# A change to a kernel

A Trainium2 kernel in raw Bass. Each change is traced through the code before it is run; then its result is given, and at the end why.

## The inputs

From the reference program:

~~~python
D_MODEL = 1024
BATCH = 1
SEQ = 1024
DEPTH = 2
N_EVEN = (DEPTH + 1) // 2
N_ODD = DEPTH // 2
HEAD_DIM = 64
ATTN_HEADS = D_MODEL // (2 * HEAD_DIM)
ATTN_KV_HEADS = max(1, ATTN_HEADS // 4)
WINDOW = 128
ATTN_BLOCK = 128
SSM_D_INNER = D_MODEL // 2
SSM_HEAD_DIM = 64
SSM_HEADS = SSM_D_INNER // SSM_HEAD_DIM
SSM_GROUPS = 2
SSM_D_STATE = 128
SSM_CONV = 4
SSM_CHUNK = 128
SSM_CONV_CH = SSM_D_INNER + 2 * SSM_GROUPS * SSM_D_STATE
Q_COLS = ATTN_HEADS * HEAD_DIM
KV_COLS = ATTN_KV_HEADS * HEAD_DIM
MIX_WIDTH = Q_COLS + SSM_D_INNER
IN_COLS = Q_COLS + 2 * KV_COLS + SSM_D_INNER + SSM_CONV_CH + SSM_HEADS
CONV_CH = D_MODEL
CONV_KERNEL = 31
MOE_GROUPS = 4
MOE_EXPERTS_PER_GROUP = 8
MOE_EXPERTS = MOE_GROUPS * MOE_EXPERTS_PER_GROUP
MOE_TOP_K = 2
EXPERT_FF = D_MODEL // 2
MOE_BLOCK = 128
RMS_EPS = 1e-6
LN_EPS = 1e-5
kernel_name = 'hybrid_swa_ssd_conformer_hmoe'
~~~

The reference program's inputs, by name, type and shape:

~~~text
x: float32 [1, 1024, 1024]
mix_norm_g: float32 [1, 1024]
w_in: float32 [1, 1024, 2312]
q_norm_g: float32 [1, 64]
k_norm_g: float32 [1, 64]
attn_sinks: float32 [1, 8]
ssm_conv_w: float32 [1, 4, 1024]
ssm_conv_b: float32 [1, 1024]
ssm_dt_bias: float32 [1, 8]
ssm_a_log: float32 [1, 8]
ssm_d: float32 [1, 8]
ssm_out_norm_g: float32 [1, 512]
w_out: float32 [1, 1024, 1024]
conv_norm_g: float32 [1, 1024]
conv_w_pw1: float32 [1, 1024, 2048]
conv_b_pw1: float32 [1, 2048]
conv_w_dw: float32 [1, 31, 1024]
conv_b_dw: float32 [1, 1024]
conv_ln_g: float32 [1, 1024]
conv_ln_b: float32 [1, 1024]
conv_w_pw2: float32 [1, 1024, 1024]
conv_b_pw2: float32 [1, 1024]
moe_norm_g: float32 [2, 1024]
moe_w_group: float32 [2, 1024, 4]
moe_b_group: float32 [2, 4]
moe_w_expert: float32 [2, 1024, 32]
moe_b_expert: float32 [2, 4, 8]
moe_w_gate_up: float32 [2, 32, 1024, 1024]
moe_w_down: float32 [2, 32, 512, 1024]
~~~

## The kernel

This version passes the check below. Parts that the changes do not touch are left out, as marked.

~~~python
from contextlib import ExitStack
import math
import numpy as np
import concourse.bass as bass
import concourse.mybir as mybir
from concourse.alu_op_type import AluOpType as ALU
F32 = mybir.dt.float32
I32 = mybir.dt.int32
BF16 = mybir.dt.bfloat16
ACT = mybir.ActivationFunctionType
AX = mybir.AxisListType
P = 128
D = 1024
T = 1024
NT = T // P
KD = D // P
DH = 64
# ... lines 18 to 26 left out
TAPS = 31
HALO = TAPS - 1
CT = D // P
NG, EG = 4, 8
# ... lines 31 to 33 left out
NR = NG + NE
# ... lines 35 to 43 left out
LOGITS_EARLY = (0, 3)
# ... lines 45 to 54 left out
    def __init__(self, eng, sem, per=None):
        self.eng, self.sem, self.per, self.base, self.n = eng, sem, per, 0, 0
# ... lines 57 to 59 left out
        self.base, self.n = turn * self.per, 0
# ... lines 61 to 95 left out
            self.ident = sb("ident", [P, P])
# ... lines 97 to 99 left out
            self.ps = ctx.enter_context(nc.psum_tensor("ps", [P, 8, 512], F32))
# ... lines 101 to 108 left out
            self.w_router = [sb("w_router", [P, KD, NR])] * 2
# ... lines 110 to 112 left out
            self.m_ss, self.m_rstd = sb("m_ss", [P, NT]), sb("m_rstd", [P, NT])
            self.early_gu = sb("early_gu", [P, CT * (HALO + T)])
            self.early_wd = sb("early_wd", [P, KF * D])
            self.c_rows = sb("c_rows", [P, D // 2])
# ... lines 117 to 130 left out
def load_router(k, sp, n):
    I = k.i
# ... lines 133 to 139 left out
def mixer(k):
    nc, x, ident, upper, ones, mhalf, ps = k.nc, k.x, k.ident, k.upper, k.ones, k.mhalf, k.ps
    I = k.i
    G_IN, CONV_B, CONV_W, G_SSM, G_QK, ROWS = 0, 1, 2, 6, 7, 8
    with ExitStack() as ctx:
        sb = lambda name, shape, dt=F32: ctx.enter_context(nc.sbuf_tensor(name, shape, dt))
        sem = semaphores(nc, ctx)
# ... lines 147 to 150 left out
        par = sb("m_par", [P, KD, ROWS])
# ... lines 152 to 157 left out
        rstd = sb("rstd", [P, NT])
        hn = sb("hn", [P, D])
        hT = hn[:, :].rearrange("p (k t) -> p k t", k=KD)
# ... lines 161 to 202 left out
        yT = sb("m_yT", [P, KD, P])
# ... lines 204 to 217 left out
        pv_out, y_out, yT_ready, x_added = sem("pv_out"), sem("y_out"), sem("yT_ready"), sem("x_added")
# ... lines 219 to 229 left out
        tile_squared, tile_rstd = sem("tile_squared"), sem("tile_rstd")
# ... lines 231 to 476 left out
        def _(dve):
            def normalise(c, p):
                dve.tensor_scalar(hn[:, :].unsqueeze(1), x[:, at(c), :], rstd[:, at(c)], None, ALU.mult).then_inc(hn_ready, 1)
            def hT_evacuate(c, p):
                dve.wait_ge(hn_turned, c + 1)
                for half in range(2):
                    dve.tensor_tensor(hT[:, 4 * half:4 * half + 4, :], ps[:, TR + half, :].rearrange("p (k t) -> p k t", k=4),
                                      par[:, 4 * half:4 * half + 4, G_IN:G_IN + 1].to_broadcast([P, 4, P]), ALU.mult).then_inc(hT_ready, 1)
# ... lines 485 to 495 left out
            def convolve(c, p, half):
                dve.wait_ge(x0_out if half == 0 else x1_out, c + 1)
                tiles = range(4 * half, 4 * half + 4)
                for j in range(SCONV):
                    for t in tiles:
                        src, w = cb[:, t, j:j + P], par[:, t, CONV_W + j:CONV_W + j + 1]
                        if j == 0:
                            ins = dve.tensor_scalar(cv[:, t, :], src, w, par[:, t, CONV_B:CONV_B + 1], ALU.mult, ALU.add)
                        else:
                            ins = dve.scalar_tensor_tensor(out=cv[:, t, :], in0=src, scalar=w, in1=cv[:, t, :], op0=ALU.mult, op1=ALU.add)
                        ins.then_inc(conv_done, 1)
                    if j < SCONV - 1:
                        dve.wait_ge(conv_done, 32 * c + 16 * half + 4 * (j + 1))
# ... lines 509 to 556 left out
            def add_to_x(c):
                for half, bank in enumerate(out_banks(c)):
                    dve.wait_ge(o_done, 2 * c + half + 1)
                    dve.tensor_tensor(x[:, at(c), 512 * half:512 * half + 512], ps[:, bank:bank + 1, :],
                                      x[:, at(c), 512 * half:512 * half + 512], ALU.add).then_inc(x_added, 1)
# ... lines 562 to 803 left out
def moe(k, layer):
    nc, x, ident, upper, ones, mhalf, ps, I = k.nc, k.x, k.ident, k.upper, k.ones, k.mhalf, k.ps, k.i
    PAD = 1 << 16
    EARLY = LOGITS_EARLY[layer]
    w_router, b_router, g_moe, gates = k.w_router[layer], k.b_router[layer], k.g_moe[layer], k.gates
# ... lines 809 to 814 left out
    with ExitStack() as ctx:
        sb = lambda name, shape, dt=F32: ctx.enter_context(nc.sbuf_tensor(f"{name}{layer}", shape, dt))
        sem = semaphores(nc, ctx, str(layer))
# ... lines 818 to 837 left out
        ss, rstd = k.m_ss, k.m_rstd
# ... lines 839 to 856 left out
        M = early([P, 2, NT, NE], 1)
# ... lines 858 to 909 left out
        zeroed = sem("zeroed")
# ... lines 911 to 926 left out
        GATE, UP, DOWN = 2, 3, 4
# ... lines 928 to 1117 left out
        def _(pe):
# ... lines 1119 to 1124 left out
            def route(i):
                pe.wait_ge(x_copied, 2 * (i - EARLY) + 2)
                for j in range(KD):
                    mm = pe.matmul(ps[:, LOGITS, i * NR:(i + 1) * NR], xT[:, i % 2, j, :], w_router[:, j, :], start=(j == 0), stop=(j == KD - 1))
                mm.then_inc(routed, 1)
# ... lines 1130 to 1222 left out
        def _(dve):
# ... lines 1224 to 1252 left out
            for j in range(2):
# ... lines 1254 to 1258 left out
                ins = tt(M[:, j, :, :].rearrange("p i (g e) -> p i g e", g=NG), go[:].unsqueeze(3).to_broadcast([P, NT, NG, EG]),
                         met[:].unsqueeze(2).to_broadcast([P, NT, NG, EG]), ALU.mult)
                if j == 0:
                    ins.then_inc(dve_link, 1)
# ... lines 1263 to 1268 left out
            tt(ex[:], top[1][:], top[0][:], ALU.subtract).then_inc(ex_in, 1)
# ... lines 1270 to 1276 left out
            dve.wait_ge(dve_link, link.base + link.n)
# ... lines 1278 to 1281 left out
            for j in range(2):
                tt(R[:, NT * j:NT * j + NT, :], pos_row[:, :].unsqueeze(1).to_broadcast([P, NT, P]),
                   rank_sel[:, NT * j:NT * j + NT].unsqueeze(2).to_broadcast([P, NT, P]), ALU.is_equal).then_inc(rows_ready, 1)
# ... lines 1285 to 1298 left out
            for half in range(2):
                dve.tensor_copy(tabT_rows[:].rearrange("p b (g h t) -> p h b g t", h=2, t=TB // 2)[:, half, :, :, :],
                                ps[:, TABLE, half * P // 2:(half + 1) * P // 2].rearrange("p (b t) -> p b t", t=TB // 2).unsqueeze(2)
                                .to_broadcast([P, P // TB, 4, TB // 2])).then_inc(tab_ready, 1)
# ... lines 1303 to 1311 left out
            link(tt(cmp[:], eid[:, :].unsqueeze(2).to_broadcast([P, NE, NE]), place[:, :].unsqueeze(1).to_broadcast([P, NE, NE]), ALU.is_equal))
            dve.wait_ge(spread, 2)
            row_index(ps[:, TOTALS, FIXED:NE], FIXED, NE)
            link(tt(cmp[:], cmp[:], eid[:, :].unsqueeze(1).to_broadcast([P, NE, NE]), ALU.mult))
# ... lines 1316 to 1320 left out
            def xT_evacuate(p, tokens, out):
                for half in range(2):
                    tt(xT[:, p, 4 * half:4 * half + 4, 0:tokens], ps[:, TRN + half, :].rearrange("p (k t) -> p k t", k=4)[:, :, 0:tokens],
                       g_exp[:, 4 * half:4 * half + 4].unsqueeze(2).to_broadcast([P, 4, tokens]), ALU.mult).then_inc(out, 1)
# ... lines 1325 to 1344 left out
            def count_overflow():
# ... lines 1346 to 1352 left out
                link(tt(excess[:], counts, cap_e[:], ALU.subtract))
                link(ts(extra[:], excess[:], 0.0, None, ALU.is_gt))
                for j in range(1, T // P):
                    link(stt(out=extra[:], in0=excess[:], scalar=float(j * P), in1=extra[:], op0=ALU.is_gt, op1=ALU.add))
            def place_overflow():
                link(dve.tensor_tensor_scan(incl[:], one_row[:], extra[:], 0.0, ALU.mult, ALU.add))
                link(dve.tensor_copy(n_over[:], incl[:, NE - 1:NE]))
                link(tt(cmp[:], incl[:].unsqueeze(1).to_broadcast([P, MAX_OVER, NE]), eid[:].unsqueeze(2).to_broadcast([P, MAX_OVER, NE]), ALU.is_le))
# ... lines 1361 to 1363 left out
                link(tt(shift[:], incl[:], extra[:], ALU.subtract))
                link(stt(out=shift[:], in0=shift[:], scalar=float(P), in1=cap_e[:], op0=ALU.mult, op1=ALU.subtract))
# ... lines 1366 to 1389 left out
            def over(j):
                dve.wait_ge(o_idx, j * 16 + 16)
                ts(over_h[:], over_slot[:], float(T), float(-T), ALU.is_ge, ALU.mult).then_inc(o_index, 1)
# ... lines 1393 to 1406 left out
C_GAIN, C_BA, C_BG, C_BDW, C_LNG, C_LNB, C_ROWS = TAPS, TAPS + 1, TAPS + 2, TAPS + 3, TAPS + 4, TAPS + 5, TAPS + 6
def load_conformer_rows(k, sp):
    I = k.i
    for at0, name, n in ((0, "conv_w_dw", TAPS), (C_GAIN, "conv_norm_g", 1), (C_BA, "conv_b_pw1", 2),
                         (C_BDW, "conv_b_dw", 1), (C_LNG, "conv_ln_g", 1), (C_LNB, "conv_ln_b", 1)):
        src = I[name][0] if n == TAPS else I[name].rearrange("a (n d) -> (a n) d", d=D)
        for half in range(2):
# ... lines 1414 to 1482 stand in the diff
        def _(sp):
# ... lines 1484 to 1504 stand in the diff
            def turn_x(i):
                pe.wait_ge(scale_ready, i + 1)
                if i >= 2:
                    pe.wait_ge(hT_low, i - 1)
                    pe.wait_ge(hT_high, 4 * (i - 1))
                for j in range(KD):
# ... lines 1511 to 1544 stand in the diff
                    mm = pe.transpose(ps[:, TURN1 + j // 4, (j % 4) * P:(j % 4 + 1) * P], conv[:, j, i * P:(i + 1) * P], ident[:])
                mm.then_inc(turned1, 1)
            def turn_back(i):
# ... lines 1548 to 1570 stand in the diff
            pe.wait_ge(hT_low, HT)
            pe.wait_ge(hT_high, 4 * HT)
            project_gate(0)
# ... lines 1574 to 1637 stand in the diff
            def square(i):
                act.wait_ge(x_sum, 2 * i + 2)
                if i:
                    act.wait_ge(squared, i)
                act.activation(junk, x[:, i, :], ACT.Square, accum_out=ss[:, i:i + 1]).then_inc(squared, 1)
            def spread(i):
# ... lines 1644 to 1677 stand in the diff
                    act.wait_ge(turned2, i - 1)
                un = un_of(i)
                for half in range(2):
                    act.activation(un[:, 2 * half:2 * half + 2, :], ps[:, TURN1 + half, :].rearrange("p (a t) -> p a t", a=2), ACT.Identity,
                                   bias=nb[:, i:i + 1], scale=rs[:, i:i + 1]).then_inc(un_ready, 1)
            def silu(i):
                act.wait_ge(turned2, i + 1)
                if i >= 2:
                    act.wait_ge(pw2_done, 2 * i - 2)
                yT = yT_of(i)
# ... lines 1688 to 1737 stand in the diff
                pool.tensor_tensor(rstd[:, i:i + 1], ss[:, i:i + 1], mhalf[:, 0:1], ALU.pow).then_inc(rstd_ready, 1)
            pool.wait_ge(turned, NT)
            for i in range(NT):
                pool.dma_start(x[:, i, :], I["conv_b_pw2"][0, :].partition_broadcast(P), accum_op=ALU.add).then_inc(biased, 16)
            def layer_norm_row(i):
                pool.wait_ge(mv_ready, i + 1)
                link(pool.tensor_scalar(rs[:, i:i + 1], mv[:, i, 1:2], LN_EPS, None, ALU.add))
# ... lines 1745 to 1765 stand in the diff
            pool.tensor_tensor(k.m_rstd[:, 0:SQUARED_EARLY], k.m_ss[:, 0:SQUARED_EARLY], mhalf[:, 0:SQUARED_EARLY], ALU.pow).then_inc(tile_rstd, 1)
        @block.vector
        def _(dve):
            def combine(i):
                dve.wait_ge(y_loaded[i], 32)
                for j, rows_of in enumerate((y0, y1)):
                    if j:
                        dve.wait_ge(x_sum, 2 * i + 1)
                    dve.scalar_tensor_tensor(out=x[:, i, :], in0=rows_of[:, i, :], scalar=k.gates[:, j, i:i + 1], in1=x[:, i, :],
# ... lines 1775 to 1788 stand in the diff
                    dve.bn_stats(stats[:, i, half, :], ps[:, TURN1 + half, :]).then_inc(stats_ready, 1)
                dve.wait_ge(stats_ready, 2 * i + 2)
                dve.bn_aggr(mv[:, i, :], stats[:, i, :, :]).then_inc(mv_ready, 1)
# ... lines 1792 to 1854 stand in the diff
          "moe_norm_g", "moe_w_group", "moe_b_group", "moe_w_expert", "moe_b_expert", "moe_w_gate_up",
          "moe_w_down"]
def kernel(**inputs):
# ... lines 1858 to 1865 left out
    out = nc.dram_tensor("out", (1, T, D), F32, kind="ExternalOutput").ap()
# ... lines 1867 to 1869 left out
~~~

## The check

Each version is built for the chip and then run in the instruction-level simulator with its race detector on. The run must end, and the outputs must be finite and agree with the reference within bounds. A version can fail by a data race, a semaphore race, a deadlock, NaN or inf, wrong values, a read of memory that it has not written, or a refusal by the build. The simulator fills memory that was never written with NaN and refuses most reads of bytes that still belong to an earlier tile. The race detector takes semaphore waits and drains, with what follows from them, as order. Queue order serves between TensorE's matmuls and transposes, except in the row-tile case below; on another engine it does not order a compute instruction's write after an earlier compute instruction's read, whatever the distance. It also counts as data races, when nothing orders them, two engines on one PSUM bank and 32-partition quadrant, reads included; two matmuls from different row tiles of one tiling mode into one bank and quadrant; and two Pool instructions in which different Q7 cores both read or both write the same 16 partitions, the cores being counted from each operand's start partition. A wait on an engine's compute instruction covers its earlier compute instructions. Most reads of SBUF or PSUM bytes last written under another tensor's name are refused, padding included.

## Change 1, to the kernel above

~~~diff
--- before.py
+++ after.py
@@ -1414,69 +1414,81 @@
             sp.dma_start(k.c_rows[C_ROWS * half + at0:C_ROWS * half + at0 + n, :], src[:, D // 2 * half:D // 2 * half + D // 2]).then_inc(k.rows_loaded, 16)
 def conformer(k):
     nc, x, ident, mhalf, ps, I = k.nc, k.x, k.ident, k.mhalf, k.ps, k.i
-    PE_TAPS = (4, 2)
-    PE_TAPS_ADDED = (4, 1)
-    ADDED = 3
     HALF = T // 2
     HT = NT // 2
-    UNITS = 2 * CT
-    added_units = [unit for unit in range(UNITS) if unit % CT != CT - 1]
-    pe_taps = lambda unit: (PE_TAPS_ADDED if unit in added_units else PE_TAPS)[unit // CT]
-    added_taps = lambda unit: ADDED if unit in added_units else 0
-    dve_taps = lambda unit: TAPS - pe_taps(unit) - added_taps(unit)
-    added_before = lambda unit, p: sum(ADDED for n, u in enumerate(added_units) if n % 2 == p and u < unit)
-    steps_to = lambda unit: sum(dve_taps(n) + 1 for n in range(unit))
+    HS = 15
+    STREAM = T // 2
+    PAIRS = 16
+    SPLIT = (0, 1, CT - 1)
+    UNIT_AT = ([(0, 0), (1, 0)] + [(c, h) for c in range(2, CT - 1) for h in range(2)]
+               + [(CT - 1, 0), (CT - 1, 1), (0, 1), (1, 1)])
+    UNITS = len(UNIT_AT)
+    PIECES = ([(0, 0, STREAM // 2), (1, 0, STREAM // 2)] + [(c, 0, STREAM) for c in range(2, CT - 1)]
+              + [(CT - 1, 0, STREAM // 2), (CT - 1, STREAM // 2, STREAM), (0, STREAM // 2, STREAM), (1, STREAM // 2, STREAM)])
+    FIRST_HALF_PIECES = CT
+    NP = len(PIECES)
+    ADDED_OF = {n: 4 if PIECES[n][2] - PIECES[n][1] == STREAM else 3 for n in range(NP) if n not in (FIRST_HALF_PIECES - 1, NP - 1)}
+    ADDED = max(ADDED_OF.values())
+    added_taps = lambda n: ADDED_OF.get(n, 0)
+    added_pieces = sorted(ADDED_OF)
+    added_before = lambda n: sum(added_taps(m) for m in range(n))
+    units_for = lambda n: 1 + max(i for i, (c, h) in enumerate(UNIT_AT) if c == PIECES[n][0] and STREAM // 2 * h < PIECES[n][2])
+    steps = lambda n: 2 + PAIRS + 1 + (PAIRS - 1 - added_taps(n) - 1) + (PAIRS - added_taps(n) - 1)
+    steps_to = lambda n: sum(steps(m) for m in range(n))
+    visit_of = [sum(UNIT_AT[i][0] != UNIT_AT[i - 1][0] for i in range(1, n + 1)) for n in range(UNITS)]
+    VISITS = visit_of[-1] + 1
+    channels_of = [UNIT_AT[visit_of.index(v)][0] for v in range(VISITS)]
+    units_to = [max(n for n in range(UNITS) if visit_of[n] == v) + 1 for v in range(VISITS)]
     with ExitStack() as ctx:
         sb = lambda name, shape, dt=F32: ctx.enter_context(nc.sbuf_tensor(name, shape, dt))
         sem = semaphores(nc, ctx)
         w_pw2 = sb("w_pw2", [P, KD, D])
         conv = sb("conv", [P, CT, T])
         hT = sb("c_hT", [P, KD, T])
-        u = k.early_gu[:, :].rearrange("p (c t) -> p c t", c=CT)
+        u = k.early_gu[:, 0:2 * CT * (HS + STREAM)].rearrange("p (s c t) -> p s c t", s=2, c=CT)
         wa, wg = (k.early_wd[:, 2 * KD * P * n:2 * KD * P * (n + 1)].rearrange("p (a k n) -> p a k n", a=2, k=KD) for n in range(2))
         par = sb("par", [P, CT, C_ROWS])
+        gs = sb("gs", [P, CT, PAIRS])
         ss, rstd = sb("c_ss", [P, NT]), sb("c_rstd", [P, NT])
         sig = sb("sig", [P, 2, HALF])
-        diag = sb("diag", [P, 2, max(PE_TAPS), P])
-        prod = sb("prod", [P, 2, ADDED, HALF])
-        acc = sb("acc", [P, 2, HALF])
+        prod = sb("prod", [P, ADDED, T])
+        acc = sb("acc", [P, 2, STREAM])
+        dd = sb("dd", [P, 2, HS + STREAM])
         stats, mv = sb("stats", [P, NT, 2, 6]), sb("mv", [P, NT, 2])
         rs, nb = sb("rs", [P, NT]), sb("nb", [P, NT])
-        scale = prod[:, 0, 0, 0:2 * P].rearrange("p (a t) -> p a t", a=2)
+        scale = prod[:, 0, 0:2 * P].rearrange("p (a t) -> p a t", a=2)
         y0, y1 = conv, w_pw2
         y_rows = k.ybuf.rearrange("(j p n) d -> j p n d", j=2, n=NT)
         tile_squared, tile_rstd = sem("c_tile_squared"), sem("c_tile_rstd")
         un_of = lambda i: hT[:, 4 * (i % 2):4 * (i % 2) + 4, 256:512]
         yT_of = lambda i: hT[:, :, P * (i % 2):P * (i % 2) + P]
+        by_stream = lambda ap: ap.rearrange("p (s t) -> p s t", s=2)
+        in_turn = lambda ap: ap.rearrange("p (t s) -> p s t", s=2)
+        hT_tile = lambda j, i: by_stream(hT[:, j, HALF * (i // HT):HALF * (i // HT) + HALF])[:, :, P // 2 * (i % HT):P // 2 * (i % HT) + P // 2]
         rows_turned, par_ready, x_sum, squared, rstd_ready, scale_ready = (sem(n) for n in (
             "rows_turned", "par_ready", "c_x_sum", "c_squared", "c_rstd_ready", "c_scale_ready"))
         y_loaded = [sem(f"c_y_loaded{i}_") for i in range(NT)]
         turned, hT_low, hT_high, pool_link = sem("c_turned"), sem("hT_low"), sem("hT_high"), sem("c_pool_link")
         w_loaded = [sem("w_loaded0_"), sem("w_loaded1_")]
-        pw2_loaded, zeroed = sem("pw2_loaded"), sem("c_zeroed")
+        pw2_loaded, zeroed, gs_ready = sem("pw2_loaded"), sem("c_zeroed"), sem("gs_ready")
         gate_done, lin_done, sig_ready, gated = sem("gate_done"), sem("lin_done"), sem("sig_ready"), sem("gated")
-        tapped, diag_ready, pe_tapped, conv_ready = sem("tapped"), sem("diag_ready"), sem("pe_tapped"), sem("conv_ready")
-        prod_ready, added = sem("prod_ready"), [sem("added0_"), sem("added1_")]
+        tapped, conv_ready = sem("tapped"), sem("conv_ready")
+        prod_ready, added = sem("prod_ready"), sem("added")
         turned1, stats_ready, mv_ready, nb_ready = sem("turned1"), sem("stats_ready"), sem("mv_ready"), sem("nb_ready")
         un_ready, biased, turned2, yT_ready, pw2_done, x_added = (sem(n) for n in (
             "un_ready", "biased", "turned2", "c_yT_ready", "pw2_done", "c_x_added"))
         r_scaled, r_turned, r_copied, r_done, r_kept = sem("r_scaled"), sem("r_turned"), sem("r_copied"), sem("r_done"), sem("r_kept")
         EARLY = LOGITS_EARLY[1]
         w_router, g_moe = k.w_router[1], k.g_moe[1]
-        rT = [sig[:, :, :].rearrange("p a (k t) -> p (a k) t", t=P), diag[:, :, :, :].rearrange("p a n t -> p (a n) t"),
+        rT = [sig[:, :, :].rearrange("p a (k t) -> p (a k) t", t=P), prod[:, 0, :].rearrange("p (k t) -> p k t", t=P),
               acc[:, :, :].rearrange("p a (k t) -> p (a k) t", t=P)]
-        R_BANK = (0, 1, 2)
-        R_LOGITS = 3
         block = ctx.enter_context(nc.Block())
-        GATE, LIN, TAP, TURN1, TURN2 = 0, 1, 3, 4, 6
-        TURN_CONV_IN = {9: 0, 10: 1, 12: 2, 14: 3}
-        NORMALISE_IN = {9: 0, 11: 1, 13: 2, 15: 3}
-        TURN_BACK_IN = {10: 0, 12: 1, 14: 2}
-        PROJECT_BACK_IN = {10: (0, 0), 11: (0, 1), 12: (1, 0), 13: (1, 1), 14: (2, 0), 15: (2, 1)}
-        pw2_bank = lambda i: TURN2 if i < HT else 2 * (i % 2)
-        def load_w(sp, unit):
+        GATE, LIN, TURN1, TURN2 = 0, 1, 4, 6
+        BACK, R_TURN, R_LOGITS = 0, 2, 3
+        PARAM = 3
+        def load_w(sp, v):
             w = I["conv_w_pw1"].rearrange("a (k p) n -> p (a k) n", p=P)
-            c, p = unit % CT, unit % 2
+            c, p = channels_of[v], v % 2
             sp.dma_start(wg[:, p, :, :], w[:, :, D + c * P:D + c * P + P]).then_inc(w_loaded[p], 16)
             sp.dma_start(wa[:, p, :, :], w[:, :, c * P:c * P + P]).then_inc(w_loaded[p], 16)
         @block.sync
@@ -1484,21 +1496,20 @@
             for i in range(NT):
                 sp.dma_start(y0[:, i, :], y_rows[0, :, i, :]).then_inc(y_loaded[i], 16)
                 sp.dma_start(y1[:, i, :], y_rows[1, :, i, :]).then_inc(y_loaded[i], 16)
-                if i == 2:
+                if i == HT - 1:
                     load_w(sp, 0)
             load_w(sp, 1)
             sp.wait_ge(x_sum, 2 * NT)
             sp.dma_start(w_pw2[:, :, :], I["conv_w_pw2"].rearrange("a (k p) n -> p (a k) n", p=P)).then_inc(pw2_loaded, 16)
-            for unit in range(2, UNITS):
-                sp.wait_ge(lin_done, unit - 1)
-                load_w(sp, unit)
-                if unit == CT:
+            for v in range(2, VISITS):
+                sp.wait_ge(lin_done, units_to[v - 2])
+                load_w(sp, v)
+                if v == CT // 2:
                     load_router(k, sp, 1)
             sp.wait_ge(lin_done, UNITS)
             load_first_down(k, sp, 1)
-            sp.wait_ge(prod_ready, ADDED * len(added_units))
-            sp.wait_ge(pe_tapped, UNITS)
-            sp.wait_ge(conv_ready, UNITS)
+            sp.wait_ge(prod_ready, 2 * added_before(NP))
+            sp.wait_ge(conv_ready, 2 * NP)
             load_first_gate_up(k, sp, 1)
         @block.tensor
         def _(pe):
@@ -1511,34 +1522,25 @@
                     mm = pe.matmul(ps[:, TURN1 + 2 * (i % 2) + j // 4, (j % 4) * P:(j % 4 + 1) * P], x[:, i, j * P:(j + 1) * P], scale[:, i % 2, :],
                                    start=True, stop=True)
                 mm.then_inc(turned, 1)
-            def project_gate(unit):
-                tokens = slice(HALF * (unit // CT), HALF * (unit // CT) + HALF)
-                pe.wait_ge(w_loaded[unit % 2], 32 * (unit // 2 + 1))
-                if unit:
-                    pe.wait_ge(sig_ready, unit)
+            def project_gate(n):
+                h, p = UNIT_AT[n][1], visit_of[n] % 2
+                pe.wait_ge(w_loaded[p], 32 * (visit_of[n] // 2 + 1))
+                if n:
+                    pe.wait_ge(sig_ready, n)
                 for j in range(KD):
-                    mm = pe.matmul(ps[:, GATE, :], wg[:, unit % 2, j, :], hT[:, j, tokens], start=(j == 0), stop=(j == KD - 1))
+                    mm = pe.matmul(ps[:, GATE, :], wg[:, p, j, :], hT[:, j, HALF * h:HALF * h + HALF], start=(j == 0), stop=(j == KD - 1))
                 mm.then_inc(gate_done, 1)
-            def project_lin(unit):
-                tokens = slice(HALF * (unit // CT), HALF * (unit // CT) + HALF)
-                if unit >= 2:
-                    pe.wait_ge(gated, unit - 1)
+            def project_lin(n):
+                h, p = UNIT_AT[n][1], visit_of[n] % 2
+                if n >= 2:
+                    pe.wait_ge(gated, n - 1)
                 for j in range(KD):
-                    mm = pe.matmul(ps[:, LIN + unit % 2, :], wa[:, unit % 2, j, :], hT[:, j, tokens], start=(j == 0), stop=(j == KD - 1))
+                    mm = pe.matmul(ps[:, LIN + n % 2, :], wa[:, p, j, :], hT[:, j, HALF * h:HALF * h + HALF], start=(j == 0), stop=(j == KD - 1))
                 mm.then_inc(lin_done, 1)
-            def convolve(unit):
-                pe.wait_ge(gated, unit + 1)
-                pe.wait_ge(diag_ready, unit + 1)
-                if unit:
-                    pe.wait_ge(conv_ready, unit)
-                for n in range(pe_taps(unit)):
-                    j = dve_taps(unit) + n + HALF * (unit // CT)
-                    mm = pe.matmul(ps[:, TAP, :], diag[:, unit % 2, n, :], u[:, unit % CT, j:j + HALF], start=(n == 0), stop=(n == pe_taps(unit) - 1))
-                mm.then_inc(pe_tapped, 1)
             def turn_conv(i):
-                pe.wait_ge(conv_ready, CT * (i // HT + 1))
-                for p in range(2):
-                    pe.wait_ge(added[p], 16 * added_before(CT * (i // HT + 1), p))
+                pieces = FIRST_HALF_PIECES if i < HT else NP
+                pe.wait_ge(conv_ready, 2 * pieces)
+                pe.wait_ge(added, 16 * added_before(pieces))
                 if i:
                     pe.wait_ge(un_ready, 2 * i)
                 for j in range(CT):
@@ -1548,23 +1550,39 @@
                 pe.wait_ge(un_ready, 2 * i + 2)
                 if i:
                     pe.wait_ge(yT_ready, CT * i)
-                if 0 < i <= HT:
-                    pe.wait_ge(x_added, 2 * i)
                 un = un_of(i)
                 for j in range(CT):
                     mm = pe.transpose(ps[:, TURN2 + j // 4, (j % 4) * P:(j % 4 + 1) * P], un[:, j // 2, (j % 2) * P:(j % 2 + 1) * P], ident[:])
                 mm.then_inc(turned2, 1)
             def project_back(i, half):
                 pe.wait_ge(yT_ready, CT * i + CT)
-                if i >= HT + 2:
-                    pe.wait_ge(x_added, 2 * i - 2)
+                if i:
+                    pe.wait_ge(x_added, 2 * i - 1 + half)
                 yT = yT_of(i)
                 for j in range(CT):
-                    mm = pe.matmul(ps[:, pw2_bank(i) + half, :], yT[:, j, :], w_pw2[:, j, 512 * half:512 * half + 512], start=(j == 0), stop=(j == CT - 1))
+                    mm = pe.matmul(ps[:, BACK + half, :], yT[:, j, :], w_pw2[:, j, 512 * half:512 * half + 512], start=(j == 0), stop=(j == CT - 1))
                 mm.then_inc(pw2_done, 1)
+            def turn_rows(t, half):
+                n = 2 * t + half
+                if n == 0:
+                    pe.wait_ge(gated, UNITS)
+                else:
+                    pe.wait_ge(r_copied, n)
+                if half == 0:
+                    pe.wait_ge(x_added, 2 * t + 2)
+                for j in range(4):
+                    mm = pe.transpose(ps[:, R_TURN, j * P:(j + 1) * P], x[:, t, (4 * half + j) * P:(4 * half + j + 1) * P], ident[:])
+                mm.then_inc(r_turned, 1)
+            def route(t):
+                if t == 0:
+                    pe.wait_ge(r_scaled, 1)
+                pe.wait_ge(r_copied, 2 * t + 2)
+                for j in range(KD):
+                    mm = pe.matmul(ps[:, R_LOGITS, t * NR:(t + 1) * NR], rT[t][:, j, :], w_router[:, j, :], start=(j == 0), stop=(j == KD - 1))
+                mm.then_inc(r_done, 1)
             pe.wait_ge(k.rows_loaded, 16 * 6 * 2)
             for j in range(CT // 2):
-                mm = pe.transpose(ps[:, TAP, j * 2 * C_ROWS:(j + 1) * 2 * C_ROWS], k.c_rows[0:2 * C_ROWS, j * P:(j + 1) * P], ident[0:2 * C_ROWS, 0:2 * C_ROWS])
+                mm = pe.transpose(ps[:, PARAM, j * 2 * C_ROWS:(j + 1) * 2 * C_ROWS], k.c_rows[0:2 * C_ROWS, j * P:(j + 1) * P], ident[0:2 * C_ROWS, 0:2 * C_ROWS])
             mm.then_inc(rows_turned, 1)
             for i in range(HT + 1):
                 turn_x(i)
@@ -1574,64 +1592,38 @@
             project_lin(0)
             for i in range(HT + 1, NT):
                 turn_x(i)
-            for unit in range(1, UNITS):
-                if unit == CT:
+            for n in range(1, UNITS):
+                if n == UNIT_AT.index((2, 1)):
                     pe.wait_ge(hT_low, NT)
                     pe.wait_ge(hT_high, 4 * NT)
-                project_gate(unit)
-                project_lin(unit)
-                if unit in TURN_BACK_IN:
-                    turn_back(TURN_BACK_IN[unit])
-                convolve(unit - 1)
-                if unit in PROJECT_BACK_IN:
-                    pe.wait_ge(pw2_loaded, 16)
-                    project_back(*PROJECT_BACK_IN[unit])
-                if unit in TURN_CONV_IN:
-                    turn_conv(TURN_CONV_IN[unit])
-            def turn_rows(i):
-                for half in range(2):
-                    n = 2 * i + half
-                    if n >= 3:
-                        pe.wait_ge(r_copied, n - 2)
-                    for j in range(4):
-                        mm = pe.transpose(ps[:, R_BANK[n % 3], j * P:(j + 1) * P], x[:, i, (4 * half + j) * P:(4 * half + j + 1) * P], ident[:])
-                    mm.then_inc(r_turned, 1)
-            def route(i):
-                pe.wait_ge(r_copied, 2 * i + 2)
-                for j in range(KD):
-                    mm = pe.matmul(ps[:, R_LOGITS, i * NR:(i + 1) * NR], rT[i][:, j, :], w_router[:, j, :], start=(j == 0), stop=(j == KD - 1))
-                mm.then_inc(r_done, 1)
-            turn_back(3)
-            convolve(UNITS - 1)
-            project_back(3, 0)
-            project_back(3, 1)
-            pe.wait_ge(x_added, 2 * EARLY)
+                project_gate(n)
+                project_lin(n)
+            turn_conv(0)
+            turn_back(0)
+            pe.wait_ge(pw2_loaded, 16)
             pe.wait_ge(sig_ready, UNITS)
-            turn_rows(0)
-            turn_rows(1)
-            turn_conv(HT)
-            pe.wait_ge(r_scaled, 1)
-            route(0)
-            route(1)
-            turn_rows(2)
-            turn_back(HT)
-            for i in range(HT, NT):
-                if i + 1 < NT:
+            pe.wait_ge(gated, UNITS - 1)
+            for i in range(NT):
+                if i + 1 < NT and i + 1 != HT:
                     turn_conv(i + 1)
-                if i == HT:
-                    route(2)
-                    pe.wait_ge(r_copied, 2 * EARLY)
-                if i == HT + 1:
-                    pe.wait_ge(r_kept, 1)
                 project_back(i, 0)
-                if i + 1 < NT:
+                if 1 <= i <= EARLY:
+                    turn_rows(i - 1, 0)
+                if 2 <= i <= EARLY + 1:
+                    route(i - 2)
+                if i + 1 < NT and i + 1 != HT:
                     turn_back(i + 1)
                 project_back(i, 1)
+                if 1 <= i <= EARLY:
+                    turn_rows(i - 1, 1)
+                if i + 1 == HT:
+                    turn_conv(HT)
+                    turn_back(HT)
         @block.scalar
         def _(act):
             junk = sig[:, :, :].rearrange("p a t -> p (a t)")
             act.wait_ge(rows_turned, 1)
-            turned_rows = ps[:, TAP, 0:CT * C_ROWS].rearrange("p (j h n) -> p h j n", h=2, n=C_ROWS)
+            turned_rows = ps[:, PARAM, 0:CT * C_ROWS].rearrange("p (j h n) -> p h j n", h=2, n=C_ROWS)
             for half in range(2):
                 act.activation(par[:, CT // 2 * half:CT // 2 * half + CT // 2, :], turned_rows[:, half, :, :], ACT.Copy).then_inc(par_ready, 1)
             act.wait_ge(par_ready, 2)
@@ -1644,34 +1636,28 @@
                 act.wait_ge(rstd_ready, i + 1)
                 if i >= 2:
                     act.wait_ge(turned, i - 1)
-                act.activation(scale[:, i % 2, :], ident[:], ACT.Copy, scale=rstd[:, i:i + 1]).then_inc(scale_ready, 1)
+                act.activation(by_stream(scale[:, i % 2, :]), in_turn(ident[:]), ACT.Copy, scale=rstd[:, i:i + 1]).then_inc(scale_ready, 1)
             def hT_evacuate(i):
                 act.wait_ge(turned, i + 1)
                 for j in range(4, KD):
-                    act.activation(hT[:, j, i * P:(i + 1) * P], ps[:, TURN1 + 2 * (i % 2) + 1, (j - 4) * P:(j - 3) * P], ACT.Copy,
+                    act.activation(hT_tile(j, i), by_stream(ps[:, TURN1 + 2 * (i % 2) + 1, (j - 4) * P:(j - 3) * P]), ACT.Copy,
                                    scale=par[:, j, C_GAIN:C_GAIN + 1]).then_inc(hT_high, 1)
-            def spread_taps(unit):
-                if unit >= 2:
-                    act.wait_ge(pe_tapped, unit - 1)
-                for n in range(pe_taps(unit)):
-                    j = dve_taps(unit) + n
-                    ins = act.activation(diag[:, unit % 2, n, :], ident[:], ACT.Copy, scale=par[:, unit % CT, j:j + 1])
-                ins.then_inc(diag_ready, 1)
-            def products(unit):
-                p = added_units.index(unit) % 2
-                act.wait_ge(gated, unit + 1)
-                if added_before(unit, p):
-                    act.wait_ge(added[p], 16 * added_before(unit, p))
-                at0 = HALF * (unit // CT)
-                for n in range(ADDED):
-                    j = TAPS - ADDED + n
-                    act.activation(prod[:, p, n, :], u[:, unit % CT, j + at0:j + at0 + HALF], ACT.Copy,
-                                   scale=par[:, unit % CT, j:j + 1]).then_inc(prod_ready, 1)
-            def sigmoid(unit):
-                act.wait_ge(gate_done, unit + 1)
-                if unit >= 2:
-                    act.wait_ge(gated, unit - 1)
-                act.activation(sig[:, unit % 2, :], ps[:, GATE, :], ACT.Sigmoid, bias=par[:, unit % CT, C_BG:C_BG + 1]).then_inc(sig_ready, 1)
+            def products(n):
+                c, k0, k1 = PIECES[n]
+                act.wait_ge(tapped, steps_to(n) + 2)
+                if added_before(n):
+                    act.wait_ge(added, 16 * added_before(n))
+                for m in range(added_taps(n)):
+                    q = PAIRS - 1 - m
+                    for s in range(2):
+                        act.activation(in_turn(prod[:, m, 0:2 * (k1 - k0)])[:, s, :], dd[:, s, q + k0:q + k1], ACT.Copy,
+                                       scale=par[:, c, 2 * q - 1 + s:2 * q + s]).then_inc(prod_ready, 1)
+            def sigmoid(n):
+                act.wait_ge(gate_done, n + 1)
+                if n >= 2:
+                    act.wait_ge(gated, n - 1)
+                c = UNIT_AT[n][0]
+                act.activation(sig[:, n % 2, :], ps[:, GATE, :], ACT.Sigmoid, bias=par[:, c, C_BG:C_BG + 1]).then_inc(sig_ready, 1)
             def normalise(i):
                 act.wait_ge(nb_ready, i + 1)
                 if i >= 2:
@@ -1688,50 +1674,42 @@
                 for j in range(CT):
                     act.activation(yT[:, j, :], ps[:, TURN2 + j // 4, (j % 4) * P:(j % 4 + 1) * P], ACT.Silu,
                                    bias=par[:, j, C_LNB:C_LNB + 1], scale=par[:, j, C_LNG:C_LNG + 1]).then_inc(yT_ready, 1)
+            PRODUCTS_BEHIND = {1: (0,), 3: (1,), 5: (2,), 7: (3,), 9: (4,), 11: (5,), 13: (6,)}
             for i in range(NT):
                 square(i)
                 if i >= 1:
                     spread(i - 1)
                 if i >= 2:
                     hT_evacuate(i - 2)
-                if i == HT + 2:
-                    spread_taps(0)
             spread(NT - 1)
             act.wait_ge(squared, NT)
             sigmoid(0)
             hT_evacuate(NT - 2)
             hT_evacuate(NT - 1)
-            for unit in range(1, UNITS):
-                spread_taps(unit)
-                sigmoid(unit)
-                if unit - 1 in added_units:
-                    products(unit - 1)
-                if unit in TURN_BACK_IN:
-                    silu(TURN_BACK_IN[unit])
-                if unit in NORMALISE_IN:
-                    normalise(NORMALISE_IN[unit])
-            silu(3)
-            act.wait_ge(gated, UNITS)
-            act.wait_ge(pe_tapped, UNITS)
-            for n in range(4):
-                act.wait_ge(r_turned, n + 1)
-                act.activation(rT[n // 2][:, 4 * (n % 2):4 * (n % 2) + 4, :].rearrange("p k t -> p (k t)"), ps[:, R_BANK[n % 3], :], ACT.Copy).then_inc(r_copied, 1)
-            SQUARES_BEHIND = {HT: (0, 1), HT + 1: (2, 3), HT + 2: (4,), HT + 3: (5,)}
-            for p in range(2):
-                act.wait_ge(added[p], 16 * added_before(UNITS, p))
-            for i in range(HT, NT):
+            for n in range(1, UNITS):
+                sigmoid(n)
+                for piece in PRODUCTS_BEHIND.get(n, ()):
+                    products(piece)
+            normalise(0)
+            silu(0)
+            products(FIRST_HALF_PIECES)
+            normalise(1)
+            silu(1)
+            products(FIRST_HALF_PIECES + 1)
+            act.wait_ge(added, 16 * added_before(NP))
+            for i in range(2, NT):
                 normalise(i)
                 silu(i)
-                for t in SQUARES_BEHIND[i]:
-                    act.wait_ge(x_added, 2 * t + 2)
-                    if t:
-                        act.wait_ge(tile_squared, t)
-                    act.activation(prod[:, 1, 0:2, :].rearrange("p a t -> p (a t)"), x[:, t, :], ACT.Square,
-                                   accum_out=k.m_ss[:, t:t + 1]).then_inc(tile_squared, 1)
+                act.wait_ge(x_added, 2 * (i - 2) + 2)
+                if i > 2:
+                    act.wait_ge(tile_squared, i - 2)
+                act.activation(prod[:, 1, :], x[:, i - 2, :], ACT.Square,
+                               accum_out=k.m_ss[:, i - 2:i - 1]).then_inc(tile_squared, 1)
         @block.gpsimd
         def _(pool):
             link = Link(pool, pool_link)
-            pool.memset(u[:, :, 0:HALO], 0.0).then_inc(zeroed, 1)
+            pool.memset(u[:, :, :, 0:HS], 0.0).then_inc(zeroed, 1)
+            pool.memset(dd[:, :, 0:HS], 0.0).then_inc(zeroed, 1)
             for i in range(NT):
                 pool.wait_ge(squared, i + 1)
                 link(pool.tensor_scalar(ss[:, i:i + 1], ss[:, i:i + 1], 1.0 / D, RMS_EPS, ALU.mult, ALU.add))
@@ -1745,21 +1723,21 @@
                 link(pool.tensor_tensor(rs[:, i:i + 1], rs[:, i:i + 1], mhalf[:, 0:1], ALU.pow))
                 link(pool.tensor_tensor(nb[:, i:i + 1], mv[:, i, 0:1], rs[:, i:i + 1], ALU.mult))
                 pool.tensor_scalar(nb[:, i:i + 1], nb[:, i:i + 1], -1.0, None, ALU.mult).then_inc(nb_ready, 1)
-            ROWS_AT = {(8, 0): 0, (9, 2): 1, (11, 2): 2, (13, 2): 3}
-            for k_, unit in enumerate(added_units):
-                c, p, at0 = unit % CT, k_ % 2, HALF * (unit // CT)
-                for n in range(ADDED):
-                    if (unit, n) in ROWS_AT:
-                        layer_norm_row(ROWS_AT[unit, n])
-                    if n == 0:
-                        pool.wait_ge(prod_ready, ADDED * (k_ + 1))
-                        pool.wait_ge(conv_ready, unit + 1)
+            ROWS_AT = {(FIRST_HALF_PIECES, 0): 0, (FIRST_HALF_PIECES, 2): 1, (FIRST_HALF_PIECES + 1, 0): 2}
+            for n in added_pieces:
+                c, k0, k1 = PIECES[n]
+                for m in range(added_taps(n)):
+                    if (n, m) in ROWS_AT:
+                        layer_norm_row(ROWS_AT[n, m])
+                    if m == 0:
+                        pool.wait_ge(prod_ready, 2 * added_before(n + 1))
+                        pool.wait_ge(conv_ready, 2 * n + 2)
                     else:
-                        pool.wait_ge(added[p], 16 * (added_before(unit, p) + n))
-                    pool.dma_start(conv[:, c, at0:at0 + HALF], prod[:, p, n, :], accum_op=ALU.add).then_inc(added[p], 16)
+                        pool.wait_ge(added, 16 * (added_before(n) + m))
+                    pool.dma_start(conv[:, c, 2 * k0:2 * k1], prod[:, m, 0:2 * (k1 - k0)], accum_op=ALU.add).then_inc(added, 16)
             pool.wait_ge(k.router_loaded, 16 * 6 * 2)
             pool.tensor_tensor(w_router[:, :, :], w_router[:, :, :], g_moe[:, :].unsqueeze(2).to_broadcast([P, KD, NR]), ALU.mult).then_inc(r_scaled, 1)
-            for i in range(HT, NT):
+            for i in range(len(ROWS_AT), NT):
                 layer_norm_row(i)
             pool.wait_ge(tile_squared, SQUARED_EARLY)
             link(pool.tensor_scalar(k.m_ss[:, 0:SQUARED_EARLY], k.m_ss[:, 0:SQUARED_EARLY], 1.0 / D, RMS_EPS, ALU.mult, ALU.add))
@@ -1775,14 +1753,16 @@
                                              op0=ALU.mult, op1=ALU.add).then_inc(x_sum, 1)
             def hT_evacuate(i):
                 dve.wait_ge(turned, i + 1)
-                dve.tensor_tensor(hT[:, 0:4, i * P:(i + 1) * P], ps[:, TURN1 + 2 * (i % 2), :].rearrange("p (k t) -> p k t", k=4),
-                                  par[:, 0:4, C_GAIN:C_GAIN + 1].to_broadcast([P, 4, P]), ALU.mult).then_inc(hT_low, 1)
-            def gate(unit):
-                at0 = HALO + HALF * (unit // CT)
-                dve.wait_ge(lin_done, unit + 1)
-                dve.wait_ge(sig_ready, unit + 1)
-                dve.scalar_tensor_tensor(out=u[:, unit % CT, at0:at0 + HALF], in0=ps[:, LIN + unit % 2, :], scalar=par[:, unit % CT, C_BA:C_BA + 1],
-                                         in1=sig[:, unit % 2, :], op0=ALU.add, op1=ALU.mult).then_inc(gated, 1)
+                dve.tensor_tensor(hT[:, 0:4, HALF * (i // HT):HALF * (i // HT) + HALF].rearrange("p j (s t) -> p j s t", s=2)[:, :, :, P // 2 * (i % HT):P // 2 * (i % HT) + P // 2],
+                                  ps[:, TURN1 + 2 * (i % 2), :].rearrange("p (j s t) -> p j s t", j=4, s=2),
+                                  par[:, 0:4, C_GAIN:C_GAIN + 1].unsqueeze(3).to_broadcast([P, 4, 2, P // 2]), ALU.mult).then_inc(hT_low, 1)
+            def gate(n):
+                c, h = UNIT_AT[n]
+                at0 = HS + STREAM // 2 * h
+                dve.wait_ge(lin_done, n + 1)
+                dve.wait_ge(sig_ready, n + 1)
+                dve.scalar_tensor_tensor(out=u[:, :, c, at0:at0 + STREAM // 2], in0=by_stream(ps[:, LIN + n % 2, :]), scalar=par[:, c, C_BA:C_BA + 1],
+                                         in1=by_stream(sig[:, n % 2, :]), op0=ALU.add, op1=ALU.mult).then_inc(gated, 1)
             def statistics(i):
                 dve.wait_ge(turned1, i + 1)
                 for half in range(2):
@@ -1792,63 +1772,97 @@
             def add_to_x(i, half):
                 dve.wait_ge(biased, 16 * NT)
                 dve.wait_ge(pw2_done, 2 * i + half + 1)
-                dve.tensor_tensor(x[:, i, 512 * half:512 * half + 512], ps[:, pw2_bank(i) + half, :],
+                dve.tensor_tensor(x[:, i, 512 * half:512 * half + 512], ps[:, BACK + half, :],
                                   x[:, i, 512 * half:512 * half + 512], ALU.add).then_inc(x_added, 1)
-            STATS_AT = {(8, 12): 0, (10, 6): 1, (12, 6): 2, (14, 6): 3}
-            ADD_AT = {(10, 9): (0, 0), (10, 24): (0, 1), (12, 9): (1, 0), (12, 24): (1, 1), (14, 9): (2, 0), (14, 24): (2, 1),
-                      (15, 18): (3, 0), (15, 28): (3, 1)}
-            def convolve(unit):
-                c, at0 = unit % CT, HALF * (unit // CT)
-                dve.wait_ge(gated, unit + 1)
-                if unit:
-                    dve.wait_ge(conv_ready, unit)
-                for j in range(dve_taps(unit)):
-                    src, w = u[:, c, j + at0:j + at0 + HALF], par[:, c, j:j + 1]
-                    if j >= 2:
-                        dve.wait_ge(tapped, steps_to(unit) + j - 1)
-                        ins = dve.scalar_tensor_tensor(out=acc[:, j % 2, :], in0=src, scalar=w, in1=acc[:, j % 2, :], op0=ALU.mult, op1=ALU.add)
-                    elif j == 0:
-                        ins = dve.tensor_scalar(acc[:, 0, :], src, w, par[:, c, C_BDW:C_BDW + 1], ALU.mult, ALU.add)
+            def keep_rows(t, half):
+                n = 2 * t + half
+                dve.wait_ge(r_turned, n + 1)
+                dve.tensor_copy(rT[t][:, 4 * half:4 * half + 4, :].rearrange("p k t -> p (k t)"), ps[:, R_TURN, :]).then_inc(r_copied, 1)
+            GATE_AT = {(1, 30): 2, (2, 12): 4, (2, 34): 5, (3, 12): 6, (3, 34): 7, (4, 12): 8, (4, 34): 9, (5, 12): 10, (5, 34): 11,
+                       (6, 12): 12, (6, 34): 13, (7, 20): 14, (8, 8): 15}
+            STATS_AT = {(8, 4): 0, (8, 38): 1, (9, 40): 2, (10, 36): 3}
+            ADD_AT = {(9, 16): (0, 0), (9, 34): (0, 1), (10, 8): (1, 0), (10, 28): (1, 1)}
+            def between(n, step):
+                if (n, step) in GATE_AT:
+                    gate(GATE_AT[n, step])
+                if (n, step) in STATS_AT:
+                    statistics(STATS_AT[n, step])
+                if (n, step) in ADD_AT:
+                    add_to_x(*ADD_AT[n, step])
+            def convolve(n):
+                c, k0, k1 = PIECES[n]
+                base, width = steps_to(n), k1 - k0
+                even, odd = u[:, 0, c, :], u[:, 1, c, :]
+                sums, out = [acc[:, p, 0:width] for p in range(2)], [in_turn(conv[:, c, 2 * k0:2 * k1])[:, s, :] for s in range(2)]
+                dve.wait_ge(gated, units_for(n))
+                if n:
+                    dve.wait_ge(conv_ready, 2 * n)
+                    dve.wait_ge(prod_ready, 2 * added_before(n))
+                low, high = max(HS, k0), HS + k1
+                dve.tensor_tensor(dd[:, 0, low:high], odd[:, low - 1:high - 1], even[:, low:high], ALU.subtract).then_inc(tapped, 1)
+                dve.tensor_tensor(dd[:, 1, low:high], odd[:, low:high], even[:, low:high], ALU.subtract).then_inc(tapped, 1)
+                for q in range(PAIRS):
+                    src, w = even[:, q + k0:q + k1], gs[:, c, q:q + 1]
+                    if q == 0:
+                        ins = dve.tensor_scalar(sums[0], src, w, par[:, c, C_BDW:C_BDW + 1], ALU.mult, ALU.add)
+                    elif q == 1:
+                        ins = dve.tensor_scalar(sums[1], src, w, None, ALU.mult)
                     else:
-                        ins = dve.tensor_scalar(acc[:, 1, :], src, w, None, ALU.mult)
+                        dve.wait_ge(tapped, base + 2 + q - 1)
+                        ins = dve.scalar_tensor_tensor(out=sums[q % 2], in0=src, scalar=w, in1=sums[q % 2], op0=ALU.mult, op1=ALU.add)
                     ins.then_inc(tapped, 1)
-                    if unit == 0 and j in (6, 12):
-                        hT_evacuate(NT - 2 + (j == 12))
-                    if j == 20 and unit + 1 < UNITS:
-                        gate(unit + 1)
-                    if (unit, j) in STATS_AT:
-                        statistics(STATS_AT[unit, j])
-                    if (unit, j) in ADD_AT:
-                        add_to_x(*ADD_AT[unit, j])
-                dve.wait_ge(tapped, steps_to(unit) + dve_taps(unit))
-                dve.tensor_tensor(acc[:, 0, :], acc[:, 0, :], acc[:, 1, :], ALU.add).then_inc(tapped, 1)
-                dve.wait_ge(pe_tapped, unit + 1)
-                dve.wait_ge(tapped, steps_to(unit + 1))
-                dve.tensor_tensor(conv[:, c, at0:at0 + HALF], ps[:, TAP, :], acc[:, 0, :], ALU.add).then_inc(conv_ready, 1)
+                    between(n, 2 + q)
+                dve.wait_ge(tapped, base + 2 + PAIRS)
+                dve.tensor_tensor(sums[0], sums[0], sums[1], ALU.add).then_inc(tapped, 1)
+                taps = [PAIRS - 1 - added_taps(n), PAIRS - added_taps(n)]
+                step = 2 + PAIRS + 1
+                for r in range(taps[1]):
+                    for s in range(2):
+                        if r < taps[s]:
+                            q = r + 1 - s
+                            dve.wait_ge(tapped, base + (2 + PAIRS + 1 if r == 0 else 2 + PAIRS + 1 + 2 * (r - 1) + s + 1))
+                            ins = dve.scalar_tensor_tensor(out=out[s], in0=dd[:, s, q + k0:q + k1], scalar=par[:, c, 2 * q - 1 + s:2 * q + s],
+                                                           in1=out[s] if r else sums[0], op0=ALU.mult, op1=ALU.add)
+                            ins.then_inc(conv_ready if r == taps[s] - 1 else tapped, 1)
+                            step += 1
+                            between(n, step - 1)
             for i in range(NT):
                 combine(i)
                 if i == 1:
                     dve.wait_ge(par_ready, 2)
+                    pairs = par[:, :, 1:TAPS].rearrange("p c (q a) -> p c q a", a=2)
+                    dve.tensor_copy(gs[:, :, 0:1], par[:, :, 0:1]).then_inc(gs_ready, 1)
+                    dve.tensor_tensor(gs[:, :, 1:PAIRS], pairs[:, :, :, 0], pairs[:, :, :, 1], ALU.add).then_inc(gs_ready, 1)
                 if i >= 3:
                     hT_evacuate(i - 3)
             hT_evacuate(NT - 3)
-            dve.wait_ge(zeroed, 1)
+            dve.wait_ge(zeroed, 2)
+            dve.wait_ge(gs_ready, 2)
             gate(0)
-            for unit in range(UNITS):
-                convolve(unit)
-            statistics(HT)
-            for n in range(4, 2 * EARLY):
-                dve.wait_ge(r_turned, n + 1)
-                dve.wait_ge(r_copied, n)
-                dve.tensor_copy(rT[n // 2][:, 4 * (n % 2):4 * (n % 2) + 4, :].rearrange("p k t -> p (k t)"), ps[:, R_BANK[n % 3], :]).then_inc(r_copied, 1)
-            for i in range(HT, NT):
-                if i + 1 < NT:
+            hT_evacuate(NT - 2)
+            hT_evacuate(NT - 1)
+            convolve(0)
+            gate(1)
+            convolve(1)
+            gate(3)
+            for n in range(2, NP):
+                convolve(n)
+            keep_rows(0, 0)
+            keep_rows(0, 1)
+            for i in range(2, NT):
+                if i > 2 and i + 1 < NT and i + 1 != HT:
                     statistics(i + 1)
-                if i == HT:
+                add_to_x(i, 0)
+                if i <= EARLY:
+                    keep_rows(i - 1, 0)
+                add_to_x(i, 1)
+                if i <= EARLY:
+                    keep_rows(i - 1, 1)
+                if i + 1 == HT:
+                    statistics(HT)
+                if i == EARLY + 2:
                     dve.wait_ge(r_done, EARLY)
                     dve.tensor_copy(k.logits[:, 0:EARLY, :].rearrange("p i n -> p (i n)"), ps[:, R_LOGITS, 0:EARLY * NR]).then_inc(r_kept, 1)
-                for half in range(2):
-                    add_to_x(i, half)
 INPUTS = ["x", "mix_norm_g", "w_in", "q_norm_g", "k_norm_g", "attn_sinks", "ssm_conv_w", "ssm_conv_b",
           "ssm_dt_bias", "ssm_a_log", "ssm_d", "ssm_out_norm_g", "w_out", "conv_norm_g", "conv_w_pw1",
           "conv_b_pw1", "conv_w_dw", "conv_b_dw", "conv_ln_g", "conv_ln_b", "conv_w_pw2", "conv_b_pw2",
~~~

### Trace

1. Hunks in order.
 - Constants: new `PIECES`, `UNIT_AT`, `steps`, `visit_of`. `u` becomes two streams in `early_gu`; `diag` goes; `gs` and `dd` appear; `prod` is reshaped; `pe_tapped` and `diag_ready` go; `gs_ready` appears; banks are renamed.
 - `sp`: `load_w` goes by visit; closing waits on `prod_ready` and `conv_ready`.
 - `pe`: projections by unit; PE `convolve` goes; `turn_rows`, `route`, `project_back` use banks 0 to 3.
 - `act`: permuted `scale`, `hT_tile`, `products` from `dd`, new order.
 - `pool`: second memset; accumulating DMAs by piece on one `added`.
 - `dve`: stream layout in `hT` and `u`, new `convolve`, `keep_rows`, placed gates.

2. Tables. `PIECES` has 2+5+4 = 11 entries: 0 is (0,0,256), 1 is (1,0,256), 2 to 6 are full channels, 7 and 8 are channel 7, 9 and 10 the second halves of channels 0 and 1. `added_taps` is 3,3,4,4,4,4,4,0,3,3,0, sum 32. `VISITS` is 10 and `units_to` is 1,2,4,6,8,10,12,14,15,16. `units_for` is 1,2,4,6,8,10,12,13,14,15,16.

3. Space. `diag` (4096 bytes), `prod` (12288) and `acc` (4096) made 20480 per partition; `prod` (16384), `acc` (4096), `dd` (4216) and `gs` (512) make 25208, a growth of 4728. With a 32768-byte `x` assumed, the known tensors reach about 216024 after and 211296 before. Some allocations and the builder's limit are left out, so the total cannot be formed. Refusal stays a small possibility. `u` needs 2*8*527 = 8432 elements, exactly `CT * (HALO + T)`.

4. Does the permuted layout agree along the path? `activation(by_stream(scale...), in_turn(ident[:])` gives scale column 64s+t the identity column 2t+s, so turned columns are tokens 2t+s. `hT_tile` puts stream s of tile i at 256s+64*(i%4) within its half. `gate` reads `by_stream` of the bank, [P,2,256], and writes `u[:, :, c, at0:at0 + STREAM // 2]`. The orders agree.

5. Does the arithmetic agree? An even output needs w[2q]*even[k+q] for q 0..15 and w[2q-1]*odd[k+q-1] for q 1..15. `gs` holds w[2q-1]+w[2q], and `dd[:,0,i]` is odd[i-1]-even[i], weighted by `2 * q - 1 + s` with s=0. The odd output uses odd[i]-even[i] with w[2q], q 0..15. `q = r + 1 - s` starts at 1 and 0; `products` takes the top `q = PAIRS - 1 - m`. Values close. The lowest 15 columns of `u` and `dd` are zeroed by Pool, and `dve.wait_ge(zeroed, 2)` stands before use.

6. Startup order. `project_gate(0)` waits `hT_low` 4 and `hT_high` 16; ACT supplies 16 through `hT_evacuate(3)` at i=5. `turn_x(5)` follows `project_lin(0)`; ACT's `hT_evacuate(5)` at i=7 waits `turned` 6, which `turn_x(5)` supplies with `scale_ready` 6 from i=6. `sigmoid(0)` then releases `gate(0)`. The chain advances.

7. Is `prod` free of `scale` readers when `products(0)` writes it? ACT has passed `hT_evacuate(NT - 1)`, which waits `turned` 8, so every reader of `scale` has finished. Also `act.wait_ge(tapped, steps_to(n) + 2)` with n=0 waits for both `dd` writes. Closed.

8. Counting `tapped` in `convolve(0)`, with 3 added taps. `taps = [PAIRS - 1 - 3, PAIRS - 3]` = [12, 13].
 - Two `dd` writes: 2.
 - Sixteen taps: 18. Tap q waits base+2+q-1, which covers tap q-2; at q=2 that is 3, at q=15 it is 16.
 - `sums[0]` + `sums[1]`: waits 18, makes 19.
 - r=0 waits 19 on both streams; afterwards 21.
 - r=1, s=0 waits 2+16+1+0+0+1 = 20; s=1 waits 21. Both are met.
 - Through r=10 both streams add 22 increments: 41.

9. Are the last two trips consistent? The increment is `ins.then_inc(conv_ready if r == taps[s] - 1 else tapped, 1)`.
 - r=11, s=0: waits 19+20+0+1 = 40, met; r equals taps[0]-1, so it increments `conv_ready`, and `tapped` stays 41.
 - r=11, s=1: waits 19+20+1+1 = 41, met; it increments `tapped` to 42.
 - r=12, s=0: skipped, since 12 is not below 12.
 - r=12, s=1: waits `base + (2 + PAIRS + 1 + 2 * (r - 1) + s + 1)` = 19+22+1+1 = 43. Only 42 increments exist.

10. Could anything else supply the 43rd? `steps(0)` = 2+16+1+(16-1-3-1)+(16-3-1) = 19+11+12 = 42, so the code's own total says 42. Only DVE instructions inside `convolve` increment `tapped`; ACT only waits on it. `between` runs gates, statistics and additions, which increment other semaphores. The next increment is the first `dd` write of `convolve(1)`, behind this wait on the same in-order queue. The base is 0 at n=0, so no surplus from an earlier piece exists. The wait never passes.

11. Does this depend on schedule or piece? With a added taps the last odd tap waits base+49-2a against base+48-2a available: 41 against 40 for a=4, 49 against 48 for a=0. It is short by one in every piece, and the first piece already stops.

12. What stops with it? `conv_ready` stays at 1, so Pool's `pool.wait_ge(conv_ready, 2 * n + 2)` does not pass for n=0. `gate(1)` is behind the blocked wait, so PE stops at `project_lin(3)` at the latest, which needs `gated` 2. Every engine ends up waiting.

13. Is a race met earlier? `gate(0)` waits `lin_done` 1 and `sig_ready` 1, so bank 1 is finished by PE. The `conv` writes follow `combine`'s reads of `y0` through DVE's waits on its own later `tapped`. `out[0]` and `out[1]` touch alternating elements, disjoint bytes. `gs` is read after `dve.wait_ge(gs_ready, 2)`. The old `diag` waits go with `diag`. Operands are fp32 with at most three free dimensions, and `gate` takes one PSUM input. Nothing before the stop is found unordered.

14. Later places. `load_w(v)` waits `units_to[v - 2]`, which covers readers of the same slot; `GATE_AT` places gates 2, then 4 to 15, in order at steps that occur, never the uncalled step 18. Neither matters once DVE has stopped.

15. Weighing: the certain fault is the wait for `tapped` 43 in `convolve(0)`, where the last even-stream tap signals `conv_ready` instead of `tapped`. It holds on every schedule. A space refusal would come first but cannot be shown. The forecast is that the run hangs in the first convolution piece.

Verdict before the run: it deadlocks (chance of passing: 3 in 100).

### Result

The version deadlocked.

~~~text
DeadlockException: Deadlock detected!
simulate(): machine quiescent with 39 timeline(s) still parked — deadlock:
  core 0 I-10678: parked on SemWait { wait: SyncWait { sync_type: semaphore, id: 174, ant_name: Some("lin_done"), wait_mode: sem_ge_imm, wait_value: Some(4), wait_reg: None }, receive_overhead_ns: 0 }
  core 0 I-10866: parked on SemWait { wait: SyncWait { sync_type: semaphore, id: 172, ant_name: Some("gated"), wait_mode: sem_ge_imm, wait_value: Some(2), wait_reg: None }, receive_overhead_ns: 29 }
  core 0 I-11598: parked on SemWait { wait: SyncWait { sync_type: semaphore, id: 172, ant_name: Some("gated"), wait_mode: sem_ge_imm, wait_value: Some(2), wait_reg: None }, receive_overhead_ns: 8 }
[cut]
~~~

## Trying a fix

Steps 9 to 12 found it: `tapped` 43 against 42 leaves `gated` at 1, so `gated` 2 and `lin_done` 4 stay parked (message cut). The last odd wait must drop one. A second cycle, `statistics(3)` against `r_copied` 1, needs `keep_rows(0, 0)` earlier.

~~~diff
--- before.py
+++ after.py
@@ -1790,4 +1790,6 @@
                 if (n, step) in ADD_AT:
                     add_to_x(*ADD_AT[n, step])
+                if (n, step) == (NP - 1, 30):
+                    keep_rows(0, 0)
             def convolve(n):
                 c, k0, k1 = PIECES[n]
@@ -1821,5 +1823,5 @@
                         if r < taps[s]:
                             q = r + 1 - s
-                            dve.wait_ge(tapped, base + (2 + PAIRS + 1 if r == 0 else 2 + PAIRS + 1 + 2 * (r - 1) + s + 1))
+                            dve.wait_ge(tapped, base + (2 + PAIRS + 1 if r == 0 else 2 + PAIRS + 1 + 2 * (r - 1) + s + 1 - (r == taps[0])))
                             ins = dve.scalar_tensor_tensor(out=out[s], in0=dd[:, s, q + k0:q + k1], scalar=par[:, c, 2 * q - 1 + s:2 * q + s],
                                                            in1=out[s] if r else sums[0], op0=ALU.mult, op1=ALU.add)
@@ -1848,5 +1850,4 @@
             for n in range(2, NP):
                 convolve(n)
-            keep_rows(0, 0)
             keep_rows(0, 1)
             for i in range(2, NT):
~~~

The last odd tap now waits for 42, the previous odd tap, and piece bases agree with `steps`. In piece 10, `turn_rows(0, 1)` needs `r_copied` 1 before PE reaches `turn_conv(3)`, for which step 36 waits; the copy at step 30 supplies it, after `turn_rows(0, 0)`. The later chains recount without a cycle. What remains is a race or value error in the stream code, such as the interleaved writes to `conv`. Chance of passing: 77 in 100.

The patched version passed the check.

The pass shows that the run no longer stops and that the values agree; it was not run on a chip. The wait of 42 still covers the preceding odd-stream write, so the patch cures the count and adds no order. At step 30 of piece 10 the wait of `keep_rows(0, 0)` for `r_turned` 1 asks for nothing new: `add_to_x(1, 1)` at step 28 has waited for `project_back(1, 1)`, which PE issues after `turn_rows(0, 0)`. Neither hunk was run alone, so the second cycle rests on the code.

## Why change 1 failed

The rule is from the code: a wait must not ask for more increments than can precede it. Before the change every tap in DVE's `convolve` signalled `tapped`, and `conv_ready` came only from the closing addition, so a wait could count taps directly.

The second fault has a rule too: on an in-order engine, an instruction that supplies a wait must not stand behind that wait, even through another engine. DVE's `statistics(3)` at (10, 36) needs PE's `turn_conv(3)`, PE stands before it at `turn_rows(0, 1)` for `r_copied` 1, and `keep_rows(0, 0)` followed the whole piece loop. Before the change `turn_rows` rotated over three banks, ran after the last `convolve`, and ACT made the first four copies.

A chip would hang too: the count is missing in the program itself, and the Trainium skill's page on hangs names unsatisfiable semaphore waits as a cause.

The trace in hindsight. Steps 8 to 10 decided it, and they hold. The pass settles the space doubt of step 3, since the patched version allocates the same tensors.

The trace missed the second deadlock, which was not run in isolation. Step 14 checked the order of `GATE_AT`, but did not follow `STATS_AT` at (10, 36) across PE to the copy that it needs. The patched version makes that copy at (10, 30), before the wait; `keep_rows(0, 1)` may stay behind the piece loop, because PE asks for `r_copied` 2 only after `turn_conv(3)`.

To carry over. When a chain's last instruction signals a different semaphore and two interleaved chains differ in length, recount the final trip's wait against the increments that really precede it. Then follow the waits behind the first stop, since it can hide a second cycle.
